# A change to a kernel

A Trainium2 kernel in raw Bass. Each change is traced through the code before it is run; then its result is given, and at the end why.

## The inputs

From the reference program:

~~~python
D_MODEL = 1024
BATCH = 1
SEQ = 512
DEPTH = 2
DEC_BATCH = 8
DEC_SEQ = 1
PAST_LEN = 2048
PAGE_SIZE = 128
EPS = 1e-6
N_SUB = 3
MACARON_W = 0.5
D_FF = 2816
HG_HEADS = 8
HG_KEY = 128
HG_VAL = 128
HG_WIDTH = HG_HEADS * HG_VAL
HG_CHUNK = 64
SSM_HEADS = 16
SSM_HEAD_DIM = 64
SSM_INNER = SSM_HEADS * SSM_HEAD_DIM
SSM_GROUPS = 4
SSM_STATE = 128
SSM_CONV = 4
SSM_CONV_CH = SSM_INNER + 2 * SSM_GROUPS * SSM_STATE
SSM_CHUNK = 64
AB_SIZES = (HG_HEADS * HG_KEY, HG_HEADS * HG_KEY, HG_WIDTH, HG_WIDTH, SSM_INNER, SSM_CONV_CH, SSM_HEADS)
AB_IN = sum(AB_SIZES)
AB_OUT = HG_WIDTH + SSM_INNER
MLA_HEADS = 16
MLA_Q_RANK = 512
MLA_KV_RANK = 256
MLA_NOPE = 128
MLA_ROPE = 64
MLA_V = 128
MLA_SCALE = (MLA_NOPE + MLA_ROPE) ** -0.5
ROPE_THETA = 10000.0
Q_BLOCK = 128
kernel_name = "hgrn2_ssd_mla_macaron_adaln_step"
F32 = jnp.float32
~~~

The reference program's inputs, by name, type and shape:

~~~text
x_prompt: float32 [1, 512, 1024]
x_sample: float32 [8, 1, 1024]
c_prompt: float32 [1, 1024]
c_sample: float32 [8, 1024]
state_hgrn: float32 [8, 8, 128, 128]
state_ssm: float32 [8, 16, 128, 64]
state_conv: float32 [8, 3, 2048]
cache_ckv: float32 [160, 128, 256]
cache_kpe: float32 [160, 128, 64]
page_table: int32 [8, 16]
ada_w: float32 [2, 1024, 9216]
ada_b: float32 [2, 9216]
norm_pre: float32 [2, 3, 1024]
norm_post: float32 [2, 3, 1024]
ffn_wg: float32 [2, 2, 1024, 2816]
ffn_wu: float32 [2, 2, 1024, 2816]
ffn_wd: float32 [2, 2, 2816, 1024]
w_in_ab: float32 [1024, 7184]
w_out_ab: float32 [2048, 1024]
hg_lb_logits: float32 [3, 1024]
hg_norm: float32 [1024]
ssm_conv_w: float32 [4, 2048]
ssm_conv_b: float32 [2048]
ssm_dt_bias: float32 [16]
ssm_a_log: float32 [16]
ssm_d: float32 [16]
ssm_norm: float32 [1024]
mla_w_dq: float32 [1024, 512]
mla_g_q: float32 [512]
mla_w_uq: float32 [512, 3072]
mla_w_dkv: float32 [1024, 320]
mla_g_kv: float32 [256]
mla_w_uk: float32 [256, 16, 128]
mla_w_uv: float32 [256, 16, 128]
mla_w_o: float32 [2048, 1024]
~~~

## The kernel

This version passes the check below. Parts that the changes do not touch are left out, as marked.

~~~python
from contextlib import ExitStack
import numpy as np
import concourse.bass as bass
from concourse import mybir
F32 = mybir.dt.float32
F32R = mybir.dt.float32r
BF16 = mybir.dt.bfloat16
I32 = mybir.dt.int32
ALU = mybir.AluOpType
ACT = mybir.ActivationFunctionType
AX_X = mybir.AxisListType.X
P = 128
D = 1024
DC = D // P
NP_ = 512
NB = 8
T = NP_ + NB
HT = T // 2
FC = 2816 // P
NSEQ = 1 + NB
NMOD = 3 * DC
EPS = 1e-6
CH = 128
NCH = NP_ // CH
LEVELS = (64, 32, 16, 8, 4, 2, 1)
HG = 8
SG_ = 4
GH = 4
HD = 64
MH = 16
RC = 2
ROPE = 64
PAGE = 128
NPAGE = 16
PAST = PAGE * NPAGE
QR_ = 32
QUARTERS = P // QR_
PAGE_W = 4 * PAGE + 64
SCALE = float((128 + 64) ** -0.5)
NEG = -1e30
_COLS = {}
_WIDTH = []
for _table, _entries in enumerate((
        (("ident", P), ("ones", P), ("fold", P), ("eps", 1), ("scratch", 1)),
        (("reset", NP_), ("sel", NB * P), ("sel16", 16 * P), ("causal", P), ("neg", P), ("cos", T), ("sin", T),
         ("perm", P), ("own", NB * NB)))):
    _at = 0
    for _name, _n in _entries:
        _COLS[_name] = (_table, _at, _at + _n)
        _at += _n
    _WIDTH.append(_at)
def constants():
    tables = [np.zeros((P, n), np.float32) for n in _WIDTH]
    def put(name, a):
        t, a0, a1 = _COLS[name]
        tables[t][:a.shape[0], a0:a1] = a.reshape(a.shape[0], a1 - a0)
    r = np.arange(P)
    put("ident", np.eye(P))
# ... lines 59 to 66 stand in the diff
    put("sel16", sel16)
    put("causal", (r[:, None] <= r[None, :]).astype(np.float32))
    put("neg", np.where(r[None, :] <= r[:, None], 0.0, NEG))
    half = ROPE // 2
    inv = (10000.0 ** (-np.arange(half, dtype=np.float32) / half)).astype(np.float32)
    pos = np.concatenate([np.arange(NP_), np.full(NB, PAST)]).astype(np.float32)
    ang = (inv[:, None] * pos[None]).astype(np.float32)
    put("cos", np.tile(np.cos(ang), (4, 1)))
    put("sin", np.concatenate([-np.sin(ang), np.sin(ang)] * 2))
    perm = np.zeros((P, P))
    perm[(r // ROPE) * ROPE + (r + half) % ROPE, r] = 1
    put("perm", perm)
    put("fold", (r[:, None] % QR_ == r[None, :] % QR_).astype(np.float32))
    own = np.full((QR_, NB, NB), NEG)
    own[:, np.arange(NB), np.arange(NB)] = 0
    put("own", own)
    masks = np.zeros((P, len(LEVELS), QR_), np.int32)
    s, u = r[:, None], r[:, None] // QR_ * QR_ + r[None, 0:QR_]
    for n, m in enumerate(LEVELS):
        masks[:, n] = (s // (2 * m) == u // (2 * m)) & ((s // m) % 2 == 0) & ((u // m) % 2 == 1)
    return tables[0], tables[1], masks
FFN0_DONE, HGRN_DONE, FFN3_DONE = 2, 4, 9
WS = 24
LOADS = {}
def _plan():
    LOADS["mod"] = 0
    n = NMOD // 3
    for layer in range(2):
        for sub in range(3):
            s = layer * 3 + sub
            if sub != 1:
                LOADS["up", s] = n
                n += FC
            elif layer == 0:
                LOADS["hgrn"] = n
                n += 2 * HG
                LOADS["ssm"] = n
                n += 2 * SG_
            else:
                LOADS["latent"] = n
                n += 3
                LOADS["pairs"] = n
                n += MH // 2
                LOADS["heads"] = n
                n += MH // 2
                LOADS["uv"] = n
                n += 2
            LOADS["down", s] = n
            n += DC
    return n
_plan()
def build_program(nc, A, O):
    ctx = ExitStack()
    with ctx:
# ... lines 121 to 130 left out
        PS = ctx.enter_context(nc.psum_tensor("PS", [P, 8, 512], F32))
        CT = sb("consts", [P, _WIDTH[0]])
# ... lines 133 to 137 left out
        R = sb("inv_rms", [P, T])
# ... lines 139 to 141 left out
        CS = sb("silu_c", [P, DC, QR_])
# ... lines 143 to 148 left out
        HGRN_END = 18304
        PARTS, (WH, WB, WL_, SILU), (CT2, MSK) = shared(
            "weight_parts", _WIDTH[1] + len(LEVELS) * P,
            [("w_hi", [P, 2, DC * P], F32R), ("w_bf", [P, 2, DC * P], BF16), ("w_rest", [P, 2, DC * P], BF16),
             ("gate", [P, 2, T], F32)],
            [("mixer_consts", [P, _WIDTH[1]], F32), ("level_masks", [P, len(LEVELS), QR_], I32)])
        BIG, (GH_, GB, GL, MST), (_, OCH, OCB, SQ), (_, GHH, _, GHB, GHL, GWL) = shared(
            "arena", 23600,
            [("gu_hi", [P, FC, T], F32R), ("gu_bf", [P, FC, T], BF16), ("gu_rest", [P, FC, T], BF16),
             ("mod_space", [P, 3 * P + 2 * DC * NSEQ], F32)],
            [("heads", [P, 2 * DC, T], F32), ("heads_hi", [P, 2 * DC, T], F32R), ("heads_bf", [P, 2 * DC, T], BF16),
             ("squares", [P, 2, T], F32)],
            [("hgrn_heads", [P, DC, T], F32), ("hgrn_in_hi", [P, DC, T], F32R),
             ("hgrn_space", [P, HGRN_END - 2 * DC * T], F32), ("hgrn_in_bf", [P, DC, T], BF16),
             ("hgrn_in_rest", [P, DC, T], BF16), ("hgrn_w_rest", [P, 2, DC * P], BF16)])
        def const(name, rows=P):
            table, a0, a1 = _COLS[name]
            return (CT, CT2)[table][0:rows, a0:a1]
        IDENT, ONES = const("ident"), const("ones")
        class Arena:
            def __init__(self, t, start=0):
                self.t, self.at = t, start
            def take(self, *shape, rows=P):
                n = int(np.prod(shape))
                ap = self.t[0:rows, self.at:self.at + n]
                self.at += n
                assert self.at <= self.t.shape[1], self.at
                if len(shape) == 1:
                    return ap
                names = "abcd"[:len(shape)]
                return ap.rearrange(f"p ({' '.join(names)}) -> p {' '.join(names)}",
                                    **{k: v for k, v in zip(names, shape)})
        NORMED = Arena(BIG).take(DC, T)
        ar = Arena(MST)
        MS = ar.take(3 * P)
        CR = ar.take(DC, NSEQ)
        CE = ar.take(DC, NSEQ)
        ar = Arena(BIG)
        OC = ar.take(16, T)
        mix0 = ar.at
        LB = ar.take(3, HG)
        LMX = ar.take(HG)
        HVEC = ar.take(3, HG)
        HP = ar.take(3)
        E2 = ar.take(T)
        QS, KK, FG, GS = ar.take(T), ar.take(T), ar.take(T), ar.take(T)
        E2R = ar.take(T)
        BB = ar.take(NP_)
        KD = ar.take(NP_)
        KDT = ar.take(NCH, P)
# ... lines 199 to 210 stand in the diff
        S0 = ar.take(NB, P)
        VK = ar.take(NB, P)
        assert ar.at <= HGRN_END
        ar = Arena(BIG, mix0)
        CW = ar.take(SG_, 4, 5)
        CWG = ar.take(4, 5)
        DSK = ar.take(SG_, 2)
        SNW = ar.take(SG_, 2)
        DSN = ar.take(4)
        DTW = ar.take(DC, 16)
        SMS = ar.take(4, rows=16)
        DT = ar.take(T, rows=16)
        LA = ar.take(T, rows=16)
        DTT = ar.take(NCH, 16)
        BT = ar.take(NCH, 16)
        DTS = ar.take(16, rows=NB)
        DTG = ar.take(NCH, GH)
        BTG = ar.take(NCH, GH)
        DTSG = ar.take(GH, rows=NB)
        SELG = ar.take(GH, P, rows=16)
        XR = ar.take(4, T)
        DTV, DTE = XR[0:16, 0, :], XR[0:16, 1, :]
        CV = ar.take(4, T)
        STC = ar.take(4, 3, NB)
        GZ = ar.take(2, T)
        XD = ar.take(NCH, GH, HD)
        XW = ar.take(NCH, GH, HD)
        XDS = ar.take(GH * HD, rows=NB)
        BTK = ar.take(NCH, P)
        CBM = ar.take(NCH, P)
        WL = ar.take(GH, NCH)
        EL = ar.take(GH, NCH)
        EA = ar.take(GH, NB)
        SS = ar.take(NCH, GH, HD)
        EV = ar.take(4, T)
        SEG = EV[:, :, 0:NP_]
        yar = Arena(Y.rearrange("p a b -> p (a b)"))
        SM0 = yar.take(NB, GH, HD)
        CEX = yar.take(GH, NP_)
        SUU = CV[:, 0:2, :]
        ar = Arena(BIG, mix0)
        GQ = ar.take(4)
        GKV = ar.take(RC)
        CKV = ar.take(RC, T)
        KPE = ar.take(T)
        QL = ar.take(RC, MH, NB)
        QPS = ar.take(MH, NB, rows=ROPE)
        OL = ar.take(RC, MH, NB)
        CKVS = ar.take(RC, P, rows=NB)
        mla0 = ar.at
# ... lines 261 to 265 left out
        ar = Arena(BIG, mla0)
# ... lines 267 to 280 left out
        QLB = ar.take(RC, QR_)
        QPB = ar.take(2, QR_)
        PTD = ar.take(4, P)
        PTO = ar.take(QR_, rows=NB)
        DST = ar.take(10)
        ROW = ar.take(QR_ + P, rows=1)
        PD = ar.take(4, PAGE)
        PDO = ar.take(NB, rows=QR_)
# ... lines 289 to 292 left out
        war = Arena(WF, 2 * HEAD_W)
        yar = Arena(Y.rearrange("p a b -> p (a b)"))
        aar = Arena(AD)
        car = Arena(PARTS)
        mar = Arena(PARTS, _WIDTH[1])
# ... lines 298 to 336 left out
        h_vf = sem("h_vf")
        h_vt = sem("h_vt")
        h_exp = sem("h_exp")
        h_v = sem("h_v")
# ... lines 341 to 454 left out
        def pair(bank, cols=HT, rows=P):
            return PS[0:rows, bank:bank + 2, 0:cols]
        def two(ap):
            return ap.rearrange("p (a b) -> p a b", a=2)
# ... lines 459 to 512 left out
        def _(sp):
            sp.dma_start(CT[:, :], A["const"]).then_inc(const_in, 16)
# ... lines 515 to 652 left out
        def _(pe):
            fence = fencer(pe)
            pe.sem_inc(w_free, 2)
            def product(bank, weights, moving, rows=P):
                n = len(weights)
                for k in range(n):
                    for hf in range(2):
                        last = pe.matmul(PS[0:rows, bank + hf, 0:HT], weights[k], moving[k][:, hf * HT:(hf + 1) * HT],
# ... lines 661 to 695 left out
            def mod_sums_of(weights):
                for k in range(DC):
                    q = k % QUARTERS
                    last = pe.matmul(PS[q * QR_:(q + 1) * QR_, 4, 0:3 * P], CS[:, k, :],
                                     weights[:, k * 3 * P:(k + 1) * 3 * P], start=(k < 4), stop=(k >= 4))
                last.then_inc(mod_sums, 1)
            def mod_fold(s, i, jj):
                pe.wait_ge(mod_copied, i * 2 + (s * 8 + jj + 1))
                for c in range(3):
                    last = pe.matmul(PS[:, 5, c * NSEQ:(c + 1) * NSEQ], MS[:, c * P:(c + 1) * P],
                                     const("fold")[:, 0:NSEQ], start=True, stop=True)
# ... lines 707 to 759 left out
                def next_sums(i, jj):
                    pe.wait_ge(ada_arrived, i * 32 + (16 * (8 * s + jj + 1)))
                    mod_sums_of(AD)
                def step(i, jj, before=None, after_up=False):
                    if after_up:
                        pe.wait_ge(gu_taken, FFN_OF[s] * FC + FC + 1)
                    elif s < 5:
                        next_sums(i, jj)
                    pe.wait_ge(y_taken, i * 2 + (s * DC + jj + 1))
                    groups = per_load(stage)
                    for j in range(groups):
                        g, buf = group(stage, i, jj, j)
                        if after_up:
                            pe.wait_ge(gu_ready, FFN_OF[s] * FC + j * DC + tiles_in(stage, j))
                        if after_up and j == 1:
                            pe.wait_ge(gu_taken, FFN_OF[s] * FC + FC + 2)
                            if s < 5:
                                next_sums(i, jj)
                        if before:
                            pe.wait_ge(w_bf_ready, g + 1)
                            pe.wait_ge(w_rest_ready, g + 1)
                            product_by_tile(2 * jj, buf, tiles_in(stage, j), j * DC, *parts, j == 0, j == groups - 1,
                                            lambda k: before(j * DC + k)).then_inc(part_done, 1)
                        else:
                            product_by_pass(g, 2 * jj, buf, tiles_in(stage, j), j * DC, *parts, j == 0,
                                            j == groups - 1).then_inc(part_done, 1)
                    if s < 5:
                        mod_fold(s + 1, i, jj)
                step(0, 0, heads if mixer else None, not mixer)
                step(0, 1)
                with pe.Fori(1, DC // 2) as i:
                    for jj in range(2):
                        step(i, jj)
                fence()
            def split_product(bank, weights, between):
                half = DC // 2
                for k in range(DC):
                    if k == half:
                        between()
                    for hf in range(2):
                        last = pe.matmul(PS[:, bank + hf, 0:HT], weights[k], H[:, k, hf * HT:(hf + 1) * HT],
                                         start=(k == 0), stop=(k == DC - 1))
                return last
            def hgrn():
                def project(h, c, bank, between=None):
                    product_by_pass(hgrn_group(h, c), bank, c % 2, DC, 0, GHH, GHB, GHL, True, True,
                                    (GWH, GWB, GWL), between).then_inc(part_done, 1)
                def head(h, more):
                    pe.wait_ge(h_done, h + 1)
                    project(h, GATE, 4)
                    project(h, VALUE, 6)
# ... lines 811 to 821 stand in the diff
                        last = pe.transpose(PS[:, 4, c * P:(c + 1) * P], KD[:, c * CH:(c + 1) * CH], IDENT)
                    last.then_inc(h_kt, 1)
                    for n in range(1 + len(LEVELS)):
                        if n >= 1:
                            pe.wait_ge(h_qk, h * 7 + n)
                        pe.wait_ge(h_ptk, h * 8 + (n + 1))
                        lhs, rhs = (KK, QS) if n == 0 else (DL[:, n - 1, :], DL[:, n - 1, :])
                        m = LEVELS[n - 1] if n in (1, 2) else QR_
                        for c in range(NCH):
                            for at in range(0, CH, 2 * m if n in (1, 2) else m):
                                keys = c * CH + at
                                queries = keys + m if n in (1, 2) else keys
                                col = queries if n in (1, 2) else c * QR_
                                last = pe.matmul(PS[at:at + m, n % 2, col:col + m], lhs[:, keys:keys + m],
                                                 rhs[:, queries:queries + m], start=True, stop=True)
                        last.then_inc(h_p, 1)
                        if n == 0:
                            pe.wait_ge(h_kdt, h + 1)
                            for c in range(NCH):
                                last = pe.matmul(PS[:, 5, c * P:(c + 1) * P], KDT[:, c, :], VV[:, c, :],
                                                 start=True, stop=True)
                            last.then_inc(h_u, 1)
                    if more:
                        project(h + 1, FORGET, 2)
                    pe.wait_ge(h_vk, h + 1)
                    pe.wait_ge(h_att, h + 1)
                    pe.wait_ge(h_s, h + 1)
                    for c in range(NCH):
                        cc = slice(c * CH, (c + 1) * CH)
                        last = pe.matmul(PS[:, 6, cc], VV[:, c, :], AT[:, c, :], start=True, stop=(c == 0))
                        if c:
                            last = pe.matmul(PS[:, 6, cc], ST[:, c - 1, :], QI[:, cc], start=False, stop=True)
                    last.then_inc(h_o, 1)
                    pe.wait_ge(s_new, h + 1)
                    for b in range(NB):
                        last = pe.matmul(PS[:, 7, b:b + 1], S0[:, b, :], QS[:, NP_ + b:NP_ + b + 1],
                                         start=True, stop=True)
                    last.then_inc(h_o, 1)
                    def sums():
                        pe.wait_ge(h_sq, h + 1)
                        product(4, [ONES], [SQO]).then_inc(h_ss, 1)
                    if more:
                        project(h + 1, QUERY, 0, sums)
                    else:
                        sums()
                project(0, FORGET, 2)
                project(0, QUERY, 0)
                pe.wait_ge(vec_in, 64)
                with pe.Fori(0, HG - 1) as h:
                    head(h, True)
                head(HG - 1, False)
                fence()
            def ssm():
# ... lines 875 to 877 left out
                product(0, [DTW[:, k, :] for k in range(DC)], rows_of(H, DC), rows=16).then_inc(d_pe, 1)
                product(XBANK[1], tiles(slot, DC, DC), rows_of(H, DC)).then_inc(g_proj, 1)
                pe.wait_ge(d_step, 4)
                for c in range(NCH):
                    pe.transpose(PS[:, 6, c * 16:(c + 1) * 16], DT[:, c * CH:(c + 1) * CH], IDENT[0:16, 0:16])
                    pe.transpose(PS[:, 7, c * 16:(c + 1) * 16], LA[:, c * CH:(c + 1) * CH], IDENT[0:16, 0:16])
                pe.transpose(PS[0:NB, 7, NCH * 16:(NCH + 1) * 16], DT[:, NP_:T], IDENT[0:16, 0:16]).then_inc(d_pe, 1)
                fence()
                def group_of_heads(g, more):
# ... lines 887 to 896 left out
                    for c in range(NCH):
                        for x in range(2):
                            pe.transpose(PS[:, 4 + c // 2, (c % 2) * 256 + x * P:(c % 2) * 256 + (x + 1) * P],
                                         CV[:, x, c * CH:(c + 1) * CH], IDENT)
                        pe.transpose(PS[:, 6, c * P:(c + 1) * P], CV[:, 2, c * CH:(c + 1) * CH], IDENT)
                    for x in range(2):
                        pe.transpose(PS[0:NB, 7, x * P:(x + 1) * P], CV[:, x, NP_:T], IDENT)
# ... lines 904 to 913 left out
                    for c in range(NCH):
                        cc = slice(c * CH, (c + 1) * CH)
# ... lines 916 to 927 left out
                    for b in range(NB):
                        last = pe.matmul(PS[:, b // 2, (b % 2) * 256:(b % 2 + 1) * 256],
                                         const("sel", NB)[:, b * P:(b + 1) * P], XDS, start=True, stop=True)
# ... lines 931 to 933 left out
                    for j in range(GH):
                        lo = (j % 2) * HD
                        for c in range(NCH):
                            cc = slice(c * CH, (c + 1) * CH)
# ... lines 938 to 960 left out
            def mla():
# ... lines 962 to 975 left out
                product(2, [const("perm")], [QR]).then_inc(m_perm, 1)
                pe.wait_ge(m_norm, 2)
                for r in range(RC):
                    last = pe.transpose(PS[0:NB, 4, r * P:(r + 1) * P], CKV[:, r, NP_:T], IDENT)
                last.then_inc(m_perm, 1)
                fence()
                def queries(i, jj):
# ... lines 983 to 991 left out
                    product(4, [const("perm")], [QR]).then_inc(p_perm, 1)
# ... lines 993 to 1030 left out
                def transposes(n, hh):
                    pe.wait_ge(p_pn, n * 8 + hh * 4 + 4)
                    for kb in range(4):
                        for qb in range(kb, 4):
                            last = pe.transpose(PS[:, kb, (qb - kb) * P:(qb - kb + 1) * P],
                                                weights_of(qb)[:, kb * P:(kb + 1) * P], IDENT)
# ... lines 1037 to 1044 left out
                def page_scores(i, jj):
                    pe.wait_ge(b_q, i * 2 + (jj + 1))
                    pe.wait_ge(k_in[jj], i * (16 * NPAGE) + 16 * NPAGE)
                    for quarter in range(4):
                        for part in range(4):
                            for q in range(QUARTERS):
                                page = PAGES[jj][4 * q + quarter]
                                out = PS[q * QR_:(q + 1) * QR_, 6, quarter * PAGE:(quarter + 1) * PAGE]
# ... lines 1053 to 1059 left out
                    own = PS[0:QR_, 7, 256:256 + NB]
# ... lines 1061 to 1063 left out
                def page_mix(i, jj):
                    pe.wait_ge(b_ptc, i * 2 + (jj + 1))
                    pe.wait_ge(b_all, i * 2 + (jj + 1))
                    for j in range(4):
                        for q in range(QUARTERS):
                            pe.matmul(PS[q * QR_:(q + 1) * QR_, 7, 0:RC * P], PTD[:, j, q * QR_:(q + 1) * QR_],
                                      PAGES[jj][4 * q + j][:, 2 * PAGE:4 * PAGE], start=(j == 0),
                                      stop=(j == 3 and q > 0))
                    pe.matmul(PS[0:QR_, 7, 0:RC * P], PTO, CKVS.rearrange("p a b -> p (a b)"),
                              start=False, stop=True).then_inc(b_o, 1)
                def step(n, more):
# ... lines 1075 to 1080 left out
                    pe.matmul(PS[0:1, 7, 264:264 + P], DST[:, 2:3], IDENT, start=True, stop=True).then_inc(b_mt, 1)
                    mixed(n, 0)
                    pe.wait_ge(b_row, n + 1)
                    pe.matmul(PS[:, 7, 392:393], ROW[:, QR_:QR_ + P], ONES[0:1, 0:1], start=True, stop=True)                        .then_inc(b_bc, 1)
                    pe.wait_ge(b_ex, n + 1)
                    for j in range(4):
                        pe.transpose(PS[:, 5, j * P:(j + 1) * P], PD[:, j, :], IDENT)
                    pe.transpose(PS[0:NB, 6, 0:QR_], PDO, IDENT[0:QR_, 0:QR_]).then_inc(b_pt, 1)
# ... lines 1089 to 1096 left out
                    pe.matmul(PS[:, 7, 393:394], const("fold"), DST[:, 6:7], start=True, stop=True).then_inc(b_tot, 1)
# ... lines 1098 to 1101 left out
                    for r in range(RC):
                        last = pe.matmul(PS[:, 7, 432 + r * MH:432 + (r + 1) * MH], OP[:, r * P:(r + 1) * P],
                                         const("fold")[:, 0:MH], start=True, stop=True)
# ... lines 1105 to 1152 left out
        def _(act):
# ... lines 1154 to 1156 left out
            def inv_rms(done, width, bank=0):
                act.activation(two(R[:, :]), pair(bank), ACT.Ln, bias=const("eps"), scale=1.0 / width)
                act.drain()
                act.activation(R[:, :], R[:, :], ACT.Exp, scale=-0.5).then_inc(done, 1)
            def pre_norm(s):
# ... lines 1162 to 1172 left out
                for c in range(DC):
# ... lines 1174 to 1176 left out
                    if s in NORM_OF:
                        act.drain()
                        act.activation(bf[:, c, :], dst[:, c, :], ACT.Copy).then_inc(bf_ready, 1)
# ... lines 1180 to 1185 left out
            def cut_group(g, buf, src, n, hi, bf):
                act.wait_ge(part_done, g + 1)
                act.activation(hi[:, buf, 0:n], src, ACT.Copy).then_inc(w_hi_ready, 1)
                act.activation(bf[:, buf, 0:n], src, ACT.Copy).then_inc(w_bf_ready, 1)
# ... lines 1190 to 1200 left out
            def ffn_up(s, f):
                def finish(i, jj):
                    act.wait_ge(part_done, group(("up", s), i, jj, 1)[0] + 3)
                    act.activation(two(SILU[:, jj, :]), pair(4 * jj), ACT.Silu).then_inc(silu_ready, 1)
                staggered(act, ("up", s), cut_of(("up", s)), finish, cut_next=cut_of(("down", s)))
            def down(s):
                stage, mixer = ("down", s), s % 3 == 1
                def finish(i, jj):
                    act.wait_ge(part_done, group(stage, i, jj, per_load(stage) - 1)[0] + 3)
                    act.activation(two(Y[:, i * 2 + jj, :]), pair(2 * jj), ACT.Copy)
                    squares = SQ[:, jj, :] if mixer else H[:, i * 2 + jj, :]
                    act.activation(two(squares), pair(2 * jj), ACT.Square).then_inc(y_taken, 1)
                if mixer:
                    for c in range(2 * DC):
                        if c % DC == 0:
                            cut_of(stage)(0, 0, c // DC)
                        if c % 2:
                            act.activation(OCH[:, c, :], OC[:, c, :], ACT.Copy).then_inc(oc_hi, 1)
                        act.activation(OCB[:, c, :], OC[:, c, :], ACT.Copy).then_inc(oc_bf, 1)
                staggered(act, stage, cut_of(stage), finish)
                fence()
            def hgrn():
                def cut(h, c, ahead=0):
                    if c in (FORGET, GATE):
                        w_ready(act, LOADS["hgrn"], h, 2 * ahead + HG_TILES[c][0])
                    cut_group(hgrn_group(h, c) + 4 * ahead, c % 2, hgrn_weights(c), DC * P, GWH, GWB)
                def projected(h, c):
                    act.wait_ge(part_done, hgrn_group(h, c) + 3)
                for c in (FORGET, QUERY):
                    cut(0, c)
                act.wait_ge(lb_exp, 1)
                act.activation(LB, LB, ACT.Exp).then_inc(lb_exp, 1)
                def forget_exp(h, ahead=0):
                    act.wait_ge(part_done, hgrn_group(h, FORGET) + (4 * ahead + 3))
                    act.activation(two(E2), pair(2), ACT.Exp, scale=-1.0).then_inc(h_exp, 1)
                def forget_log(h, ahead=0):
                    act.wait_ge(h_f, h + (ahead + 1))
                    act.activation(EB, FG[:, 0:NP_], ACT.Ln).then_inc(h_lf, 1)
                forget_exp(0)
                cut(0, GATE)
                forget_log(0)
                def head(h, more):
                    both_tables()
                    cut(h, VALUE)
                    act.wait_ge(h_d, h * 9 + 1)
                    act.activation(EB, BB, ACT.Exp).then_inc(h_ex, 1)
                    act.wait_ge(h_d, h * 9 + 2)
                    act.activation(KD, KD, ACT.Exp).then_inc(h_ex, 1)
                    for n in range(len(LEVELS)):
                        act.wait_ge(h_d, h * 9 + (3 + n))
                        act.activation(DL[:, n, :], DL[:, n, :], ACT.Exp).then_inc(h_ex, 1)
                    projected(h, QUERY)
                    act.activation(two(QS), pair(0), ACT.Silu).then_inc(h_exp, 1)
# ... lines 1254 to 1263 stand in the diff
                    act.wait_ge(h_kt, h + 1)
                    act.activation(KDT.rearrange("p a b -> p (a b)"), PS[:, 4, :], ACT.Copy).then_inc(h_kdt, 1)
                    if more:
                        both_tables()
                        forget_exp(h, 1)
                        cut(h, GATE, 1)
                    act.wait_ge(h_o, h * 2 + 2)
                    act.activation(SQO[:, 0:NP_], PS[:, 6, :], ACT.Square)
                    act.activation(SQO[:, NP_:T], PS[:, 7, 0:NB], ACT.Square).then_inc(h_sq, 1)
                    if more:
                        forget_log(h, 1)
                    else:
                        both_tables()
                    act.wait_ge(h_ss, h + 1)
                    inv_rms(h_r, P, bank=4)
                with act.Fori(0, HG - 1) as h:
                    head(h, True)
                head(HG - 1, False)
                fence()
            def ssm():
                act.wait_ge(d_step, 1)
                act.activation(DTE, DTE, ACT.Exp, scale=-1.0)
                act.activation(SMS[:, 2:3], SMS[:, 1:2], ACT.Exp).then_inc(d_act, 1)
                act.wait_ge(d_step, 2)
                act.activation(DTE, DTE, ACT.Ln).then_inc(d_act, 1)
                act.wait_ge(d_pe, 2)
                act.activation(DTT.rearrange("p a b -> p (a b)"), PS[:, 6, 0:NCH * 16], ACT.Copy)
                act.activation(BT.rearrange("p a b -> p (a b)"), PS[:, 7, 0:NCH * 16], ACT.Copy)
                act.activation(DTS, PS[0:NB, 7, NCH * 16:(NCH + 1) * 16], ACT.Copy)
                fence()
                with act.Fori(0, SG_) as g:
                    act.wait_ge(st_ok, g + 1)
                    for c in range(4):
                        act.wait_ge(g_proj, g * 6 + (c + 1))
                        if c == 2:
                            act.sem_inc(w_free, 1)
                        act.activation(two(XR[:, c, :]), pair(XBANK[c]), ACT.Copy).then_inc(g_raw, 1)
                    for z in range(2):
                        act.wait_ge(g_proj, g * 6 + (5 + z))
                        if z == 1:
                            act.sem_inc(w_free, 1)
                        act.activation(two(GZ[:, z, :]), pair(ZBANK[z]), ACT.Silu).then_inc(g_z, 1)
                        if z == 0:
                            act.wait_ge(g_conv, g + 1)
                            act.activation(CV.rearrange("p a b -> p (a b)"), CV.rearrange("p a b -> p (a b)"),
                                           ACT.Silu).then_inc(g_x, 1)
                    act.wait_ge(g_tr, g + 1)
                    act.activation(BTK.rearrange("p a b -> p (a b)"), PS[:, 6, :], ACT.Copy).then_inc(g_btk, 1)
                    act.wait_ge(g_xd, g + 1)
                    act.activation(EA.rearrange("p a b -> p (a b)"), PS[:, 7, 256:256 + GH * NB], ACT.Exp)
# ... lines 1314 to 1331 left out
            def mla():
                for c in range(4):
# ... lines 1334 to 1336 left out
                    act.activation(two(CQ[:, c, :]), pair(2 * c), ACT.Copy)
                    act.activation(two(Y[:, 4 + c, :]), pair(2 * c), ACT.Square).then_inc(m_copy, 1)
                for c in range(RC):
                    act.wait_ge(m_proj, 5 + c)
                    act.activation(two(CKV[:, c, :]), pair(2 * c + 2), ACT.Copy)
                    act.activation(two(SQL[:, c, :]), pair(2 * c + 2), ACT.Square).then_inc(m_copy, 1)
                act.wait_ge(m_proj, 7)
                act.sem_inc(w_free, 1)
                act.activation(two(QR), pair(6), ACT.Copy).then_inc(m_copy, 1)
# ... lines 1346 to 1352 left out
                act.activation(CKVS.rearrange("p a b -> p (a b)"), PS[0:NB, 4, 0:RC * P], ACT.Copy)
                fence()
                with act.Fori(0, MH // 4) as i:
                    for jj in range(2):
                        n = i * 2 + jj
                        for c in range(3):
# ... lines 1359 to 1362 left out
                            act.activation(two(dst), pair(QBANK[c]), ACT.Copy).then_inc(p_qc, 1)
                fence()
                def key_piece(i, jj, hh):
                    act.wait_ge(p_kv, i * 8 + (4 * jj + 2 * hh + 1))
                    act.activation(KN[:, hh, :], PS[:, 4, :], ACT.Copy).then_inc(p_kvc, 1)
                def value_piece(i, jj, half):
# ... lines 1369 to 1371 left out
                    act.activation(VT[jj % 2][:, 2 * half:2 * half + 2].rearrange("p a b c -> p (a b c)"), PS[:, 4, :],
                                   ACT.Copy).then_inc(p_kvc, 1)
# ... lines 1374 to 1379 left out
                def transposed(i, jj, hh):
                    act.wait_ge(p_pt, i * 4 + (jj * 2 + hh + 1))
                    for kb in range(4):
                        last = act.activation(keys_of(kb), PS[:, kb, 0:NP_ - kb * P], ACT.Copy)
                    last.then_inc(p_ptc, 1)
                def mixed(i, jj, hh):
                    act.wait_ge(p_o, i * 4 + (jj * 2 + hh + 1))
                    act.activation(OC[:, i * 4 + (jj * 2 + hh), 0:NP_], PS[:, 0, :], ACT.Copy).then_inc(p_oc, 1)
                def step(i, jj, more):
# ... lines 1389 to 1394 left out
                    act.activation(PDO, PDO, ACT.Exp, bias=DST[0:QR_, 3:4], scale=SCALE,
                                   accum_out=DST[0:QR_, 5:6])
# ... lines 1397 to 1401 left out
                    act.activation(PTD.rearrange("p a b -> p (a b)"), PS[:, 5, :], ACT.Copy)
                    act.activation(PTO, PS[0:NB, 6, 0:QR_], ACT.Copy).then_inc(b_ptc, 1)
# ... lines 1404 to 1424 left out
                for n in range(2):
                    act.activation(OC[:, 8 * n:8 * n + 8, NP_:T],
                                   PS[:, n, 0:8 * NB].rearrange("p (a b) -> p a b", a=8), ACT.Copy)
# ... lines 1428 to 1447 left out
        def _(dve):
# ... lines 1449 to 1549 left out
                    for cc in range(c, c + 2):
                        tt(X[:, cc, :], X[:, cc, :], Y[:, cc, :], ALU.add).then_inc(x_ready, 1)
            def ffn_up(s, f):
                def finish(i, jj):
                    n = i * 2 + jj
                    dve.wait_ge(silu_ready, n + (f * FC + 1))
                    gu = SILU[:, jj, :]
                    tt(two(gu), pair(4 * jj + 2), two(gu), ALU.mult).then_inc(gu_taken, 1)
                    dve.drain()
                    dve.tensor_copy(GB[:, n, :], gu)
                    dve.tensor_copy(GH_[:, n, :], gu)
                    dve.drain()
                    tt(GL[:, n, :], gu, GH_[:, n, :].bitcast(F32), ALU.subtract).then_inc(gu_ready, 1)
                staggered(dve, ("up", s), cut_of(("up", s)), finish, cut_next=cut_of(("down", s)))
            def down(s):
                stage = ("down", s)
                def begin(i, jj):
                    if s < 5:
                        mod_copy(s + 1, i, jj)
                def finish(i, jj):
                    if s < 5:
                        mod_bias(s + 1, i, jj)
                    add_squares(s, i, jj)
                clear_sum()
                if s % 3 == 1:
                    for c in range(2 * DC):
                        if c % DC == 0:
                            cut_of(stage)(0, 0, c // DC)
                        if c % 2:
                            dve.wait_ge(oc_hi, s // 3 * DC + c // 2 + 1)
                        else:
                            dve.tensor_copy(OCH[:, c, :], OC[:, c, :])
                            dve.drain()
                        tt(OCL[:, c, :], OC[:, c, :], OCH[:, c, :].bitcast(F32), ALU.subtract).then_inc(oc_rest, 1)
                staggered(dve, stage, cut_of(stage), finish, begin)
                dve.sem_inc(acc_ready, 1)
                fence()
            def sigmoid(e):
                ts(e, e, 1.0, None, ALU.add)
                dve.drain()
                dve.reciprocal(e, e)
                dve.drain()
            def hgrn():
                def cut(h, c, ahead=0):
                    dve.wait_ge(w_hi_ready, hgrn_group(h, c) + (4 * ahead + 1))
                    tt(GWL[:, c % 2, :], hgrn_weights(c), GWH[:, c % 2, :].bitcast(F32), ALU.subtract)\
                        .then_inc(w_rest_ready, 1)
                    if c in (QUERY, VALUE):
                        dve.drain()
                        dve.wait_ge(w_bf_ready, hgrn_group(h, c) + (4 * ahead + 1))
                        dve.sem_inc(w_free, 1)
# ... lines 1601 to 1606 stand in the diff
                tt(LMX, LMX, LB[:, 2, :], ALU.max)
                dve.drain()
                tt(LB, LB, bcast(LMX, 1, 3), ALU.subtract).then_inc(lb_exp, 1)
                dve.wait_ge(lb_exp, 2)
                tt(LMX, LB[:, 0, :], LB[:, 1, :], ALU.add)
                dve.drain()
                tt(LMX, LMX, LB[:, 2, :], ALU.add)
                dve.drain()
                dve.reciprocal(LMX, LMX)
                dve.drain()
                tt(HVEC[:, 0, :], LB[:, 0, :], LMX, ALU.mult)
                dve.drain()
                ts(HVEC[:, 1, :], HVEC[:, 0, :], -1.0, 1.0, ALU.mult, ALU.add)
                dve.drain()
                def forget(h, ahead=0):
                    dve.tensor_copy(HP[:, 0:2], HVEC[:, 0:2, bass.ds(h + ahead, 1)].rearrange("p a b -> p (a b)"))
                    dve.wait_ge(h_exp, h * 3 + (3 * ahead + 1))
                    ts(E2R, E2, 1e30, 1.0, ALU.min, ALU.add)
                    ts(E2, E2, 1e30, None, ALU.min)
                    dve.drain()
                    dve.reciprocal(E2R, E2R)
                    dve.drain()
                    ts(FG, E2R, HP[:, 1:2], HP[:, 0:1], ALU.mult, ALU.add).then_inc(h_f, 1)
                    stt(KK, E2, HP[:, 1:2], E2R, ALU.mult, ALU.mult)
                    cut(h, GATE, ahead)
                    dve.wait_ge(h_lf, h + (ahead + 1))
                    dve.tensor_tensor_scan(BB, const("reset"), EB, 0.0, ALU.mult, ALU.add)
                    dve.drain().then_inc(h_d, 1)
                forget(0)
                def head(h, more):
                    dve.tensor_copy(HP[:, 2:3], HVEC[:, 2, bass.ds(h, 1)])
                    cut(h, VALUE)
                    B4 = BB.rearrange("p (a b) -> p a b", b=CH)
                    tt(KD.rearrange("p (a b) -> p a b", b=CH), B4[:, :, CH - 1:CH].to_broadcast([P, NCH, CH]), B4,
                       ALU.subtract).then_inc(h_d, 1)
                    for n, m in enumerate(LEVELS):
                        b = BB.rearrange("p (a c b) -> p a c b", c=2, b=m)
                        d = DL[:, n, :].rearrange("p (a c b) -> p a c b", c=2, b=m)
                        ref = b[:, :, 0, m - 1:m].to_broadcast([P, NP_ // (2 * m), m])
                        tt(d[:, :, 1, :], b[:, :, 1, :], ref, ALU.subtract)
                        tt(d[:, :, 0, :], ref, b[:, :, 0, :], ALU.subtract).then_inc(h_d, 1)
                    dve.wait_ge(h_exp, h * 3 + 2)
                    dve.wait_ge(h_ex, h * 9 + 1)
                    tt(QI, QS[:, 0:NP_], EB, ALU.mult)
                    dve.wait_ge(h_exp, h * 3 + 3)
                    dve.wait_ge(h_ex, h * 9 + 2)
                    tt(KD, KD, KK[:, 0:NP_], ALU.mult).then_inc(h_kd, 1)
                    for n, m in enumerate(LEVELS):
                        dve.wait_ge(h_ex, h * 9 + (3 + n))
                        d = DL[:, n, :].rearrange("p (a c b) -> p a c b", c=2, b=m)
                        q = QS[:, 0:NP_].rearrange("p (a c b) -> p a c b", c=2, b=m)
# ... lines 1658 to 1663 left out
                    for n in range(1 + len(LEVELS)):
                        dve.wait_ge(h_p, h * 8 + (n + 1))
                        if n in (1, 2):
                            m = LEVELS[n - 1]
# ... lines 1668 to 1673 left out
                        src = PS[:, n % 2, 0:NCH * QR_].rearrange("p (a b) -> p a b", a=NCH)
                        if n == 0:
                            tt(AB, src, bcast(const("fold")[:, 0:QR_], 1, NCH), ALU.mult).then_inc(h_ptk, 1)
# ... lines 1677 to 1680 left out
                    for at in range(0, CH, QR_):
                        dve.tensor_copy(AT[at:at + QR_, :, at:at + QR_], AB[at:at + QR_])
# ... lines 1683 to 1712 left out
            def ssm():
                dve.wait_ge(g_in, 80)
                dve.wait_ge(d_pe, 1)
                ts(two(DTV), pair(0, rows=16), SMS[:, 0:1], None, ALU.add)
# ... lines 1717 to 1728 left out
                dve.tensor_tensor_scan(LA[:, 0:NP_], const("reset", 16), DTV[:, 0:NP_], 0.0, ALU.mult, ALU.add)
# ... lines 1730 to 1733 left out
                with dve.Fori(0, SG_) as g:
# ... lines 1735 to 1740 left out
                    dve.tensor_copy(SELG.rearrange("p a b -> p (a b)"), const("sel16", 16)[:, bass.ds(g * (GH * P), GH * P)])
# ... lines 1742 to 1762 left out
                    tt(CBM, PS[:, 6, :].rearrange("p (a b) -> p a b", a=NCH), bcast(const("causal"), 1, NCH), ALU.mult)
# ... lines 1764 to 1768 left out
                    for j in range(GH):
                        for c in range(NCH):
                            cc = slice(c * CH, (c + 1) * CH)
# ... lines 1772 to 1814 left out
            def mla():
# ... lines 1816 to 1843 left out
                def row_max(n, hh, qb):
                    dve.wait_ge(p_sc, n * 8 + (hh * 4 + 4 - qb))
                    s = PS[:, qb, 0:(qb + 1) * P]
                    tt(s[:, qb * P:], s[:, qb * P:], const("neg"), ALU.add)
# ... lines 1848 to 1868 left out
                def own_max(b):
                    dve.wait_ge(b_sc, b + 1)
                    tt(PDO, PS[0:QR_, 7, 256:256 + NB], const("own", QR_)[:, bass.ds(b * NB, NB)], ALU.add)
                    dve.reduce_max(DST[:, 0:1], PS[:, 6, :], AX_X)
                    dve.drain()
                    dve.reduce_max(DST[0:QR_, 1:2], PDO, AX_X)
# ... lines 1875 to 1879 left out
                def common_max(b):
                    dve.wait_ge(b_mt, b + 1)
                    dve.reduce_max(ROW[:, 0:QR_], PS[0:1, 7, 264:264 + P].rearrange("p (a b) -> p b a", a=QUARTERS), AX_X)
                    dve.drain()
                    ts(ROW[:, QR_:QR_ + P].rearrange("p (a b) -> p a b", a=QUARTERS),
                       bcast(ROW[:, 0:QR_], 1, QUARTERS), -SCALE, None, ALU.mult).then_inc(b_row, 1)
# ... lines 1886 to 1922 left out
            def rotate(dst, bank=2):
                tt(two(TMP), pair(bank), two(const("sin")), ALU.mult)
                tt(dst, QR, const("cos"), ALU.mult)
# ... lines 1926 to 1949 left out
def _lay_out(v):
    cat = np.concatenate
    c = np.ascontiguousarray
    out = {}
    out["const"], out["mixer_const"], out["masks"] = constants()
# ... lines 1955 to 1971 left out
    out["w_hgrn"] = np.stack([cat([q, f], axis=2), cat([i, gate], axis=2)], axis=1).reshape(2 * HG, P, 2 * DC * P)
    out["w_ssm"] = np.stack([cat([xs[0::2], xs[1::2], b], axis=2), cat([cc, z[0::2], z[1::2]], axis=2)],
# ... lines 1974 to 1979 left out
    out["ssm_small"] = np.stack([v["ssm_dt_bias"], v["ssm_a_log"]], axis=1)
# ... lines 1981 to 1988 left out
    out["ssm_d"] = np.repeat(v["ssm_d"], HD).reshape(SG_, 2, P).transpose(2, 0, 1)
# ... lines 1990 to 2017 left out
def kernel(**inputs):
# ... lines 2019 to 2021 left out
    arrays = _lay_out({n: np.asarray(a) for n, a in inputs.items()})
# ... lines 2023 to 2028 left out
    o = {n: np.asarray(r[f"out_{n}"]) for n in _OUTS}
# ... lines 2030 to 2032 left out
    def rows(a):
        a = a.transpose(3, 0, 2, 1)
        return np.concatenate([a[:, :, 0:2].reshape(a.shape[0], -1), a[:, :, 2].reshape(a.shape[0], -1),
                               a[:, :, 3].reshape(a.shape[0], -1)], axis=1)
    conv_s = rows(o["conv_sample"].reshape(SG_, P, 4, 3 * NB)).reshape(3, NB, 2048).transpose(1, 0, 2)
    return (y[None, :NP_], y[NP_:, None],
# ... lines 2039 to 2041 left out
            rows(o["conv_prompt"])[None], conv_s,
            ckv[None, :NP_], ckv[NP_:, None], kpe[None, :NP_], kpe[NP_:, None])
~~~

## The check

Each version is built for the chip and then run in the instruction-level simulator with its race detector on. The run must end, and the outputs must be finite and agree with the reference within bounds. A version can fail by a data race, a semaphore race, a deadlock, NaN or inf, wrong values, a read of memory that it has not written, or a refusal by the build. The simulator fills memory that was never written with NaN and refuses most reads of bytes that still belong to an earlier tile. The race detector takes semaphore waits and drains, with what follows from them, as order. Queue order serves between TensorE's matmuls and transposes, except in the row-tile case below; on another engine it does not order a compute instruction's write after an earlier compute instruction's read, whatever the distance. It also counts as data races, when nothing orders them, two engines on one PSUM bank and 32-partition quadrant, reads included; two matmuls from different row tiles of one tiling mode into one bank and quadrant; and two Pool instructions in which different Q7 cores both read or both write the same 16 partitions, the cores being counted from each operand's start partition. A wait on an engine's compute instruction covers its earlier compute instructions. Most reads of SBUF or PSUM bytes last written under another tensor's name are refused, padding included.

## Change 1, to the kernel above

~~~diff
--- before.py
+++ after.py
@@ -59,8 +59,9 @@
     put("ones", np.ones((P, P)))
     put("eps", np.full((P, 1), EPS))
     put("reset", np.tile((np.arange(NP_) % CH != 0), (P, 1)))
-    sel = np.zeros((NB, NB, P))
-    sel[np.arange(NB), np.arange(NB)] = 1
+    sel = np.zeros((P, NB, P))
+    for q in range(QUARTERS):
+        sel[q * QR_ + np.arange(NB), np.arange(NB)] = 1
     put("sel", sel)
     sel16 = np.zeros((16, 16, P))
     sel16[np.arange(16), np.arange(16)] = 1
@@ -199,12 +200,12 @@
         EB = ar.take(NP_)
         QI = ar.take(NP_)
         VV = ar.take(NCH, P)
-        VS = ar.take(P, rows=NB)
+        VS = Arena(PARTS, _WIDTH[1] + len(LEVELS) * QR_ + NCH * QR_).take(P)
         AT = ar.take(NCH, P)
         AB = Arena(PARTS, _WIDTH[1] + len(LEVELS) * QR_).take(NCH, QR_)
         ST = ar.take(NCH, P)
-        SQO = ar.take(T)
-        VF = SQO
+        VF = ar.take(NP_ + QR_)
+        SQO = VF[:, 0:T]
         assert ar.at <= HGRN_END - 2 * NB * P
         yar = Arena(Y.rearrange("p a b -> p (a b)"))
         DL = yar.take(len(LEVELS), NP_)
@@ -811,11 +812,15 @@
                     pe.wait_ge(h_vf, h + 1)
                     for c in range(NCH):
                         pe.transpose(PS[:, 6, c * P:(c + 1) * P], VF[:, c * CH:(c + 1) * CH], IDENT)
-                    pe.transpose(PS[0:NB, 7, 0:P], VF[:, NP_:T], IDENT).then_inc(h_vt, 1)
+                    for q in range(QUARTERS):
+                        last = pe.matmul(PS[q * QR_:(q + 1) * QR_, 7, 0:P], VF[:, NP_:NP_ + QR_], IDENT,
+                                         start=True, stop=True)
+                    last.then_inc(h_vt, 1)
                     pe.wait_ge(h_v, h + 1)
-                    for b in range(NB):
+                    for n in range(NB):
+                        b, q = n // 2 + n % 2 * 4, slice(n % 4 * QR_, (n % 4 + 1) * QR_)
                         last = pe.matmul(PS[:, 6 + b // 4, (b % 4) * P:(b % 4 + 1) * P],
-                                         const("sel", NB)[:, b * P:(b + 1) * P], VS, start=True, stop=True)
+                                         const("sel")[q, b * P:(b + 1) * P], VS[q], start=True, stop=True)
                     last.then_inc(h_vb, 1)
                     pe.wait_ge(h_kd, h + 1)
                     for c in range(NCH):
@@ -1254,10 +1259,10 @@
                     projected(h, GATE)
                     act.activation(two(GS), pair(4), ACT.Silu).then_inc(h_exp, 1)
                     projected(h, VALUE)
-                    act.activation(two(VF), pair(6), ACT.Copy).then_inc(h_vf, 1)
+                    act.activation(two(VF[:, 0:T]), pair(6), ACT.Copy).then_inc(h_vf, 1)
                     act.wait_ge(h_vt, h + 1)
                     act.activation(VV.rearrange("p a b -> p (a b)"), PS[:, 6, :], ACT.Copy)
-                    act.activation(VS, PS[0:NB, 7, 0:P], ACT.Copy).then_inc(h_v, 1)
+                    act.activation(VS, PS[:, 7, 0:P], ACT.Copy).then_inc(h_v, 1)
                     if more:
                         cut(h, FORGET, 1)
                         cut(h, QUERY, 1)
@@ -1601,6 +1606,7 @@
                 for c in (FORGET, QUERY):
                     cut(0, c)
                 dve.memset(AT, 0.0)
+                dve.memset(VF[:, T:NP_ + QR_], 0.0)
                 dve.wait_ge(vec_in, 64)
                 tt(LMX, LB[:, 0, :], LB[:, 1, :], ALU.max)
                 dve.drain()
~~~

### Trace

1. The diff, hunk by hunk.
- Constants: `sel` grows from 8 rows to 128 rows, with the 8 selector rows repeated at partitions 0, 32, 64 and 96. Its width stays `NB * P`.
- `VS` moves from `BIG` (8 rows) to `PARTS` (128 rows, 128 columns), behind `AB`.
- `VF` becomes 544 columns and `SQO` becomes its first 520 columns.
- TensorE: the transpose into `PS[0:NB, 7, 0:P]` becomes four matmuls, one per quadrant of bank 7. `h_vt` moves to the last one.
- TensorE: the eight broadcast matmuls into banks 6 and 7 are reordered and read 32-row operands from partitions 0, 32, 64 and 96. `h_vb` stays on the last one.
- ScalarE: the copy into `VF` is limited to 520 columns, and the copy into `VS` covers 128 partitions.
- VectorE: a new memset of `VF[:, 520:544]`.

2. The constant. `put` reshapes `sel` of shape [128, 8, 128] to [128, 1024], which matches columns `a0:a1` of width `NB * P`. Rows 0 to 7 are unchanged, so `const("sel", NB)` in `ssm()` reads what it read before. Within each quadrant, row b of block b is 1 and the other 31 rows are 0.

3. Space in `PARTS`. `_WIDTH[1]` = 512 + 1024 + 2048 + 128 + 128 + 520 + 520 + 128 + 64 = 5072. The size argument is 5072 + 7·128 = 5968. The masks take 7·32 = 224 columns (5072 to 5296), `AB` takes 4·32 = 128 (5296 to 5424), and `VS` takes 5424 to 5552. That is below 5968, so `assert self.at <= self.t.shape[1]` holds and `VS` is clear of `AB` and of the masks. The same bytes also belong to the first view list (`w_hi`, `w_bf`, `w_rest`, `gate`: 2048 + 1024 + 1024 + 1040 = 5136 words), which ends below 5424. `VS` is written by ScalarE under the `PARTS` name before TensorE reads it.

4. Space in `BIG`. `VS` gave back 128 columns and `VF` took 24 more, a net drop of 104. Both asserts on `ar.at` are looser than before.

5. The four new matmuls into bank 7. Each has `lhsT` = `VF[:, 512:544]` (K = 128, M = 32), `rhs` = `IDENT` (N = 128), and output `PS[32q:32q+32, 7, 0:128]`. The result is the transpose of the slice: rows 0 to 7 are the sample values and rows 8 to 31 are zero. Operands start at partition 0, so all four share one row tile and differ in column tile. They write different quadrants, each with `start=True`, so no written-bits interfere. `pe.wait_ge(h_vf, h + 1)` orders them after ScalarE's read of `pair(6)`, which covers banks 6 and 7.

6. Is the memset ordered before the read of `VF[:, 520:544]`? VectorE later runs `cut(h, VALUE)`, whose `tt(GWL...)` carries `.then_inc(w_rest_ready, 1)`, and a wait on an engine's compute instruction covers its earlier compute instructions. The body of `product_by_pass` is left out. A second chain is printed: `tt(LB, ...).then_inc(lb_exp, 1)` follows the memset, ScalarE runs `act.wait_ge(lb_exp, 1)`, and later increments `h_vf`, which TensorE waits on. That chain closes the question. `SQO` writes cover columns 0 to 519 only, so the zeros last through all 8 heads. What orders the memset after earlier users of those `BIG` bytes stands in lines left out; it sits directly behind `dve.memset(AT, 0.0)`.

7. The copy into `VS`. `act.wait_ge(h_vt, h + 1)` is met by the last of the four matmuls. The Trainium skill, page "TensorE: Matmul & The Clock Gate", states that matmuls finish in program order, so all of `PS[:, 7, 0:128]` is written by then. For head h+1, the write to `VS` follows `h_vt` = h+2, which TensorE raises after head h's reads of `VS`. `pe.wait_ge(h_v, h + 1)` holds the broadcast matmuls until both ScalarE copies out of banks 6 and 7 are done.

8. The broadcast loop, by hand. `b = n // 2 + n % 2 * 4`, row tile `n % 4`, bank `6 + b // 4`, columns `(b % 4) * 128`:
- n=0: b=0, rows 0:32, bank 6, columns 0:128
- n=1: b=4, rows 32:64, bank 7, columns 0:128
- n=2: b=1, rows 64:96, bank 6, columns 128:256
- n=3: b=5, rows 96:128, bank 7, columns 128:256
- n=4: b=2, rows 0:32, bank 6, columns 256:384
- n=5: b=6, rows 32:64, bank 7, columns 256:384
- n=6: b=3, rows 64:96, bank 6, columns 384:512
- n=7: b=7, rows 96:128, bank 7, columns 384:512

Every b is covered once. Each output is row b of the quadrant of `VS`, broadcast to 128 partitions, and the zero rows multiply finite zeros. The arithmetic equals that of the old code.

9. Are those operands legal? `const("sel")[q, ...]` and `VS[q]` are both fp32 in SBUF and start at the same partition, one of 0, 32, 64 or 96. The TensorE page lists these four as the allowed tile positions, the row taken from the operands' start partition. K = 32, M = 128 and N = 128 fit in one bank.

10. Do different row tiles meet in one bank? Every output spans `PS[:, ...]`, all four quadrants. Bank 6 is written by n=0 from row tile 0 and by n=2 from row tile 64, then by n=4 (row 0) and n=6 (row 64). Bank 7 is written from row tiles 32 and 96 in turn. All eight matmuls have K = 32 and M = 128, one tiling mode. No wait or drain stands between them: `pe.wait_ge(h_v, h + 1)` comes before the loop and `last.then_inc(h_vb, 1)` after it. The alternation keeps direct neighbours in different banks, but n and n+2 share a bank, with only queue order between them. The Trainium skill, page "PSUM — Partial Sum Buffer", states that different row tiles may not access one bank at the same time, that software has to synchronise them, and that disjoint columns of a bank and quadrant still collide. The check's rule withdraws queue order across row tiles and counts such a pair as a data race. The old loop read all operands from partition 0, a single row tile. The pair n=0 and n=2 in head 0 is therefore an unordered conflict on bank 6.

11. Semaphores. `h_vt`, `h_v`, `h_vf` and `h_vb` each still rise by one per head, so the waits for `h + 1` are met from h=0 to h=7 by the same producers. No wait was removed.

12. Weighing. Space, initialisation, values and semaphore counts close in steps 2 to 9 and 11. The fault of step 10 follows from the program text and is present on every schedule, first in head 0 when n=2 writes bank 6 from row tile 64 after n=0 wrote it from row tile 0. A refusal by the build over the operands at partition 96 would come earlier, but step 9 finds them legal. The forecast is a data race on PSUM bank 6.

Verdict before the run: it fails with a data race (chance of passing: 6 in 100).

### Result

The version failed with a data race.

~~~text
PsumBankConflict: PSUM bank conflict (core 0): PE WRITE(PS) and the earlier PE WRITE(PS) both use PSUM bank 6, partitions 0-31, and nothing orders them: the earlier instruction is PE instruction #3579 and engine PE is only synchronized with PE instructions through #3578. PSUM collision: two Tensor Engine matmuls from different row tiles (stationary operands at SBUF partitions 0 and 64, tiling mode 32x128) write the same PSUM bank quadrant (partitions 0-127 and 0-127) without ordering. The PE array runs different row tiles of one tiling mode concurrently; on trn2 this is NRT error 1004 (PSUM_COLLISION) at 4 or more fp32 columns per matmul and silently wrong sums at 1-2 columns.
Prior Instruction I-3298 :  PE Matmult wait:S[h_v]>=R[PE_tmp_3177] out=[dt.float32@PS_set+3072:[[4096, 128], [1, 128]]] in=[dt.float32@weight_parts_set+5424:[[5968, 32], [1, 128]], dt.float32@mixer_consts_set+512:[[5072, 32], [1, 128]]] start_tensor_calc=True stop_tensor_calc=True tile_size=(32, 128) tile_position=(0, 0) 
Current Instruction I-3300 :  PE Matmult out=[dt.float32@PS_set+3200:[[4096, 128], [1, 128]]] in=[dt.float32@weight_parts_set+387376:[[5968, 32], [1, 128]], dt.float32@mixer_consts_set+325248:[[5072, 32], [1, 128]]] start_tensor_calc=True stop_tensor_calc=True tile_size=(32, 128) tile_position=(64, 0) 
~~~

## Trying a fix

Step 10 found this fault: the message's PE writes I-3298 and I-3300 are n=0 and n=2, row tiles 0 and 64 on bank 6. Each bank needs one row tile, so `n % 4` becomes `n % 2`; the banks stay as `h_vb`'s consumer likely expects them.

~~~diff
--- before.py
+++ after.py
@@ -819,5 +819,5 @@
                     pe.wait_ge(h_v, h + 1)
                     for n in range(NB):
-                        b, q = n // 2 + n % 2 * 4, slice(n % 4 * QR_, (n % 4 + 1) * QR_)
+                        b, q = n // 2 + n % 2 * 4, slice(n % 2 * QR_, (n % 2 + 1) * QR_)
                         last = pe.matmul(PS[:, 6 + b // 4, (b % 4) * P:(b % 4 + 1) * P],
                                          const("sel")[q, b * P:(b + 1) * P], VS[q], start=True, stop=True)
~~~

Even n now gives b = 0 to 3 from row tile 0 into bank 6, odd n gives b = 4 to 7 from row tile 32 into bank 7, so no bank meets two row tiles. Values, space and counts stay, since every quadrant holds the same copy. Rows 64 to 127 of `VS` go unread. The remaining risk is a later fault that the stopped run hid, likely in left-out lines around `h_vb`. Chance of passing: 88 in 100.

The patched version passed the check.

The run confirms the forecast: with `n % 2`, the patched version passes, though it was not run on a chip. The patch cures the fault without added order. It gives up half of the spread: two row tiles instead of four, so no printed line reads rows 64 to 127 of `VS`, although two matmuls and the ScalarE copy still fill them. The remark on `h_vb`'s consumer guesses at left-out lines.

## Why change 1 failed

The rule comes from the check and from the Trainium skill, page "PSUM — Partial Sum Buffer": matmuls from different row tiles of one tiling mode can run at once, so queue order does not separate their writes to one bank and quadrant. Before the change, `const("sel", NB)` and the 8-row `VS` both started at partition 0; with a single row tile, queue order served. The rule is the chip's too.

The trace in hindsight. Step 10 decided it, on the loop table of step 8: it forecast the pair that the message reports.

The message bears out the offset of `VS` and the row lengths in step 3. The run also settles step 9: the build accepted the operands at partition 96. The bank 7 conflict of step 10 was not reported, since the run stopped at bank 6; the patched version does not have it. Step 6 left the memset's order after earlier users to left-out lines, and step 3 took the size argument as the row length without seeing `shared`. The patched version keeps the memset unchanged and passes.

To carry over. When matmul operands are spread over several row tiles, list the row tile and the PSUM bank and quadrants of every matmul. Two matmuls from different row tiles of one tiling mode may write one bank and quadrant only where a drain, or a wait that follows from the earlier one's completion, orders them; a wait on unrelated work does not. Check all pairs and not just direct neighbours.
